# A change to a kernel

A Trainium2 kernel in Tile. Each change is traced through the code before it is run; then its result is given, and at the end why.

## The inputs

From the reference program:

~~~python
D_MODEL = 1024
BATCH = 1
SEQ = 256
DEPTH = 2
N_HEADS = 16
HEAD_DIM = D_MODEL // N_HEADS
ROPE_DIM = HEAD_DIM // 4
ROPE_THETA = 500000.0
ATTN_SCALE = HEAD_DIM ** -0.5
DILATED_PAIRS = ((128, 1), (512, 4), (2048, 16))
N_DIL = len(DILATED_PAIRS)
BAND_BLOCK = 128
MOBA_BLOCK = 256
MOBA_TOPK = 3
MOBA_QCHUNK = 128
D_FF = 2816
CONV_WIDTH = 3
RMS_EPS = 1e-6
N_LAYERS_A = (DEPTH + 1) // 2
N_LAYERS_B = DEPTH // 2
kernel_name = "hybrid_dilated_moba_convffn"
_drawn_inputs = setup_inputs
def setup_inputs(seed: int = 0) -> dict:
    key = jax.random.key(seed)
    ks = jax.random.split(key, 16)
    hd_all = N_HEADS * HEAD_DIM
    def w(k, shape, fan_in):
        return jax.random.normal(k, shape, jnp.float32) * fan_in ** -0.5
    def gain(k, shape):
        return 1.0 + 0.1 * jax.random.normal(k, shape, jnp.float32)
    return {
        'x': jax.random.normal(ks[0], (BATCH, SEQ, D_MODEL), jnp.float32),
        'attn_norm': gain(ks[1], (DEPTH, D_MODEL)),
        'a_w_qkv': w(ks[2], (N_LAYERS_A, D_MODEL, 3 * N_DIL * hd_all), D_MODEL),
        'a_q_norm': gain(ks[3], (N_LAYERS_A, N_DIL, HEAD_DIM)),
        'a_k_norm': gain(ks[4], (N_LAYERS_A, N_DIL, HEAD_DIM)),
        'a_w_o': w(ks[5], (N_LAYERS_A, hd_all, D_MODEL), hd_all),
        'b_w_qkv': w(ks[6], (N_LAYERS_B, D_MODEL, 3 * hd_all), D_MODEL),
        'b_q_norm': gain(ks[7], (N_LAYERS_B, HEAD_DIM)),
        'b_k_norm': gain(ks[8], (N_LAYERS_B, HEAD_DIM)),
        'b_w_o': w(ks[9], (N_LAYERS_B, hd_all, D_MODEL), hd_all),
        'ffn_norm': gain(ks[10], (DEPTH, D_MODEL)),
        'ffn_w_up': w(ks[11], (DEPTH, D_MODEL, 2 * D_FF), D_MODEL),
        'ffn_conv_w': w(ks[12], (DEPTH, CONV_WIDTH, 2 * D_FF), CONV_WIDTH),
        'ffn_conv_b': 0.01 * jax.random.normal(ks[13], (DEPTH, 2 * D_FF), jnp.float32),
        'ffn_w_down': w(ks[14], (DEPTH, D_FF, D_MODEL), D_FF),
    }
def setup_inputs(seed=0):
    import zlib
    import numpy as np
    out = dict(_drawn_inputs(seed))
    spreads = {}
    factors = {'a_q_norm': 2.836,
     'a_k_norm': 2.823,
     'b_q_norm': 3.488,
     'b_k_norm': 3.897,
     'ffn_conv_b': 5.261}
    for name, (base, spread) in spreads.items():
        noise = np.random.default_rng([zlib.crc32(name.encode()), seed]).standard_normal(out[name].shape)
        drawn = base * np.exp(spread * noise) if base else spread * noise
        out[name] = __import__('jax').numpy.asarray(drawn.astype(out[name].dtype))
    for name, factor in factors.items():
        out[name] = (out[name] * factor).astype(out[name].dtype)
    return out
~~~

## The kernel

This version passes the check below. Parts that the changes do not touch are left out, as marked.

~~~python
from contextlib import ExitStack
import numpy as np
import concourse.bass as bass
import concourse.tile as tile
from concourse import mybir
from concourse.masks import make_identity
from concourse._compat import with_exitstack
F32 = mybir.dt.float32
F32R = mybir.dt.float32r
I32 = mybir.dt.int32
AF = mybir.ActivationFunctionType
ALU = mybir.AluOpType
AX = mybir.AxisListType
P = 128
D = 1024
S = 256
NH = 16
HD = 64
NG = 3
DFF = 2816
NFB = DFF // P
PK = 8 + 128 + 128 + 2 * 8 * NFB
EPS = 1e-6
HS = 4
SW = HS * HD
NSEC = NH // HS
NEG = -1.0e30
PAIRS = ((128, 1), (512, 4), (2048, 16))
RAW, WB, QB, TB, AHEAD = 6, 8, 5, 5, 5
WARM, GN = 8, 16
LATE = 12
PUMPS = (0, 0, 0, 1, 1, 1, 1, 1, 1, 1, 1, 1, 1, 0, 1, 1)
PART_TURNS = 72
PART = {"step_A": 0, "step_C": 1, "step_B": 2, "step_T": 3, "transpose": 4}, {"step_A": 0, "step_C": 1}
PLANS = (19, 19), (19, 19), (16, 24)
EARLY_TURNS = (39, 55, 173)
DELAYS = ((1, 2, 5), (1, 2, 6)), ((0, 0, 5), (4, 6, 10)), ((0, 0, 6), (5, 7, 11)), ((0, 2, 2), (1, 2, 2))
LATER = (0, 1), (2, 3)
C_TURN = (39, 35, 33)
V_TURN = {3: (0, 2), 1: (0, 3)}
OUT_UNITS = ((0, 0), (0, 1), (1, 0), (1, 1), (0, 2), (1, 2), (0, 3), (1, 3))
OUT_ORDER = (((1, (0, 0), (0, 1)), (1, (1, 0), (1, 1), (0, 2)), (2, (0, 3)), (0, (1, 2)), (1, (0, 4)), (0, (0, 5)), (0, (0, 6)),
              (0, (0, 7)), (0, (1, 3)), (1, (1, 4)), (0, (1, 5)), (1, (1, 6)), (0, (1, 7))),
             ((1, (0, 0)), (1, (0, 1)), (1, (0, 2)), (1, (0, 3)), (1, (1, 0)), (1, (1, 1)), (1, (1, 2)), (1, (0, 4)), (1, (0, 5)), (1, (0, 6)),
              (1, (0, 7)), (1, (1, 3)), (1, (1, 4)), (0, (1, 5)), (1, (1, 6)), (0, (1, 7))))
def r32(ap):
    return ap.bitcast(F32)
class Stream:
    def __init__(self, nc, pool, srcs):
        self.nc, self.pool, self.srcs = nc, pool, srcs
        self.raw, self.parts = [], []
        self.taken = self.free = self.done = 0
        self.gone = set()
    def load(self, n=RAW):
        while len(self.raw) < min(len(self.srcs), self.done + n):
            src = self.srcs[len(self.raw)]
            t = self.pool.tile(list(src.shape), F32, name="raw", bufs=RAW)
            if len(src.shape) > 3 and src.shape[2] > 1:
                for i in range(src.shape[1]):
                    self.nc.sync.dma_start(t[:, i], src[:, i])
            else:
                self.nc.sync.dma_start(t, src)
            self.raw.append(t)
    def half(self, k):
        i, h = divmod(k, 2)
        raw = self.raw[i]
        if h == 0:
            self.parts.append([self.pool.tile(list(raw.shape), F32R, name=n, bufs=WB) for n in ("whi", "wlo")])
# ... lines 69 to 78 left out
    def start(self, n=1):
        for _ in range(n):
            if len(self.parts) < min(len(self.srcs), self.free + WB):
                raw = self.raw[len(self.parts)]
                hi = self.pool.tile(list(raw.shape), F32R, name="whi", bufs=WB)
                lo = self.pool.tile(list(raw.shape), F32R, name="wlo", bufs=WB)
                self.nc.scalar.activation(hi, raw, AF.Copy)
                self.parts.append((hi, lo))
    def finish(self, n=WB, end=None):
        while self.done < (len(self.parts) if end is None else end) and n > 0:
            n -= 1
            hi, lo = self.parts[self.done]
            self.nc.vector.tensor_sub(lo, self.raw[self.done], r32(hi))
            self.done += 1
            self.load()
    def pump(self, n=1):
        self.start(n)
        self.finish()
    def take(self, n):
        while len(self.parts) < self.taken + n:
            k = len(self.parts)
            self.pump()
            assert len(self.parts) > k
        self.taken += n
        self.finish(self.taken - self.done)
        return [(i, *self.parts[i]) for i in range(self.taken - n, self.taken)]
    def release(self, *units):
        self.gone.update(u[0] for u in units)
        while self.free in self.gone:
            self.free += 1
@with_exitstack
def trunk_kernel(ctx, tc, x, a_w_qkv, a_w_o, b_w_qkv, b_w_o, ffn_norm, ffn_w_up, ffn_w_down, pack, mask_a, mask_b,
                 x_t, out):
    nc = tc.nc
    cp = ctx.enter_context(tc.tile_pool(name="cp", bufs=1))
    wp = ctx.enter_context(tc.tile_pool(name="wp", bufs=1))
    bp = ctx.enter_context(tc.tile_pool(name="bp", bufs=1))
    sp = ctx.enter_context(tc.tile_pool(name="sp", bufs=1))
    ps = ctx.enter_context(tc.tile_pool(name="ps", bufs=1, space=bass.MemoryType.PSUM))
    ctx.enter_context(tc.manual_schedule())
    def qkv_cols(w, k0, nk, c0, n, stride):
        row = w.shape[1]
        return bass.AP(tensor=w.tensor, offset=w.offset + k0 * P * row + c0,
                       ap=[[row, P], [P * row, nk], [stride, n], [1, SW]])
    def qkv_units(w, ng):
        h3 = ng * NH * HD
        for sec in range(NSEC):
            opening = ng == 3 and sec == 0
            if opening:
                yield from (bass.AP(tensor=w.tensor, offset=w.offset + k * P * w.shape[1],
# ... lines 129 to 139 left out
    def out_units(w):
        wv = w.rearrange("(k p) n -> p k n", p=P)
        for n, u in OUT_UNITS:
            yield wv[:, 2 * u:2 * u + 2, n * 512:(n + 1) * 512]
    NPAIR = NFB // 2
    NT = 3
    def downs_after(f, j, e):
        bs = (2 * f - 4, 2 * f - 3)
        if not e or f not in range(2, NPAIR - NT + 2):
            return ()
        return bs[j:j + 1] if f > 2 else bs if j else ()
# ... lines 151 to 163 left out
    ws = Stream(nc, wp, [u for l, (q, ng, o) in enumerate(((a_w_qkv[0], NG, a_w_o[0]), (b_w_qkv[0], 1, b_w_o[0])))
                         for it in (qkv_units(q, ng), out_units(o), ffn_units(l)) for u in it])
    now = [0]
    first, pre, mid, post = {}, {}, {}, {}
    def at(table, dt, fn, *args):
        table.setdefault(now[0] + dt, []).append((fn, args))
    def turn(fn, pump=2, crowded=False, hold=False):
        t = now[0]
        end = ws.done if hold else len(ws.parts) if t >= LATE else None
        n = min(pump, 1 if len(ws.parts) - ws.taken >= AHEAD else 2)
        if not crowded:
            ws.start(n)
        if t - 1 in EARLY_TURNS:
            ws.finish()
        for f, a in first.pop(t, ()):
            f(*a)
        ws.finish(1, end)
        for f, a in pre.pop(t, ()):
            f(*a)
        if crowded:
            ws.start(n)
        ws.finish(end=end)
        if fn is not None:
            fn()
        if t in EARLY_TURNS:
            ws.start(2)
        late = post.pop(t, [])
        part = PART[t >= PART_TURNS]
        late.sort(key=lambda fa: part.get(fa[0].__name__, len(part)))
        for f, a in late:
            f(*a)
        for f, a in post.pop(t, ()):
            f(*a)
        now[0] += 1
    xg = cp.tile([P, GN + 2 * D], F32, name="xr")
    gn = xg[:, 0:GN].rearrange("p (l k) -> p l k", l=2)
    xr = xg[:, GN:].rearrange("p (c n) -> p c n", c=2)
    x_T = xg[:, GN:].rearrange("p (k t) -> p k t", t=S)
    def warm_table(func):
        nc.scalar.activation(sp.tile([P, 1], F32, name="wt", bufs=1), ones, func)
    def gain_row(l):
        g = bp.tile([P, D], F32, name="kT", bufs=QB)
        nc.gpsimd.dma_start(g, ffn_norm[l:l + 1, :].to_broadcast([P, D]))
        return g
    def load_T(k, nk):
        cols = slice(GN + k * S if k else 0, GN + (k + nk) * S)
        nc.sync.dma_start(xg[:, cols], x_t[:, cols])
    load_T(0, 1)
    plain = bp.tile([P, 512], F32, name="qk", bufs=5)
    nc.vector.memset(plain[:, 0:P], 1.0)
    warm = ps.tile([P, 512], F32, name="S", bufs=4)
    for i in range(WARM):
        nc.tensor.matmul(warm[:, 0:P], plain[:, 0:P], plain[:, 0:P], start=True, stop=True)
    draft = bp.tile([P, 512], F32, name="qk", bufs=5)[:, 0:P]
    make_identity(nc, draft)
    ident_r = cp.tile([P, P], F32R, name="ident")
    nc.vector.tensor_copy(ident_r, draft)
    ident = r32(ident_r)
    ones = cp.tile([P, 1], F32, name="ones")
    nc.gpsimd.memset(ones, 1.0)
    mhalf = cp.tile([P, 2 * HS], F32, name="mhalf")
# ... lines 225 to 229 left out
    pk = bp.tile([P, 768], F32, name="pT", bufs=4)
    nc.sync.dma_start(pk[:, 0:264], pack[:, 0:264])
    taps = cp.tile([P, PK - 264], F32, name="taps")
    mA = bp.tile([P, 768], F32, name="mask", bufs=1)
# ... lines 234 to 237 left out
    CG = cp.tile([P, 2, 4, 2, 16], F32, name="CG")
    SG = cp.tile([P, 2, 4, 2, 16], F32, name="SG")
    gqk = cp.tile([P, 4], F32, name="gqk")
    def gain_tables(l, eng):
        tab, m0, m1 = ((tabs[0], 0, 6), (tabs[1], 6, 8))[l]
        for c in range(2):
            n = m1 - m0
            g = gbf[:, m0:m1]
            o = CG[:, c].rearrange("p g j d -> p (g j) d")[:, m0:m1]
            eng.tensor_mul(o, tab[:, c, 0:1, :].to_broadcast([P, n, 16]), g)
            o = SG[:, c].rearrange("p g j d -> p (g j) d")[:, m0:m1]
            eng.tensor_mul(o[:, :, 0:8], tab[:, c, 1:2, 0:8].to_broadcast([P, n, 8]), g[:, :, 8:16])
            eng.tensor_mul(o[:, :, 8:16], tab[:, c, 1:2, 8:16].to_broadcast([P, n, 8]), g[:, :, 0:8])
    def key_gains():
        nc.gpsimd.tensor_mul(gqk, gcol[:, 0, :], gcol[:, 1, :])
        nc.gpsimd.tensor_scalar(gqk, gqk, HD ** -0.5, None, op0=ALU.mult)
        nc.gpsimd.memset(gqk[0:16, :], HD ** -0.5)
        nc.gpsimd.memset(gqk[64:80, :], HD ** -0.5)
    def rsqrt_pool(ssq, scale, eps, keep=None, eng=nc.gpsimd):
        n = ssq.shape[-1]
        v = sp.tile([P, 2 * HS], F32, name="rs_v", bufs=2)[:, 0:n]
        eng.tensor_scalar(v, ssq, scale, eps, op0=ALU.mult, op1=ALU.add)
        y = sp.tile([P, 2 * HS], F32, name="rs_y", bufs=4)[:, 0:n] if keep is None else keep
        nc.gpsimd.tensor_tensor(y, v, mhalf[:, 0:n], op=ALU.pow)
        return y
    class Norm:
        def __init__(self, dst, c):
            self.dst, self.c = dst, c
            self.acc = sp.tile([P, 2], F32, name="nacc", bufs=2)
        def square(self, h):
            junk = sp.tile([P, 512], F32, name="sq", bufs=2)
            nc.scalar.activation(junk, xr[:, self.c, h * 512:(h + 1) * 512], AF.Square,
                                 accum_out=self.acc[:, h:h + 1])
        def flip(self, src, name="acc", bufs=3):
            t = ps.tile([P, 512], F32, name=name, bufs=bufs)
            for k in range(4):
                nc.tensor.transpose(t[:, k * P:(k + 1) * P], src[:, k * P:(k + 1) * P], ident)
            return t
    class FullNorm(Norm):
        def __init__(self, dst, c, gain):
            super().__init__(dst, c)
            self.gain = gain
        def scale(self):
            ssq = sp.tile([P, 1], F32, name="rn_s", bufs=4)
            nc.gpsimd.tensor_add(ssq, self.acc[:, 0:1], self.acc[:, 1:2])
            r = rsqrt_pool(ssq, 1.0 / D, EPS, sp.tile([P, 1], F32, name="rn_r", bufs=4))
            self.xn = []
            if self.c:
                ws.finish(1)
            for h in range(2):
                xn = bp.tile([P, 512], F32, name="qk", bufs=5)
                sl = slice(h * 512, (h + 1) * 512)
                nc.vector.scalar_tensor_tensor(xn, xr[:, self.c, sl], r, self.gain[:, sl], op0=ALU.mult, op1=ALU.mult)
                self.xn.append(xn)
        def transpose(self, h):
            split_T(self.dst, h * 4, 4, self.c, self.flip(self.xn[h]))
    class LateNorm(Norm):
        def __init__(self, dst, c, gain):
            super().__init__(dst, c)
            self.gain = gain
        def scale(self):
            self.ssq = sp.tile([P, 1], F32, name="rn_s", bufs=4)
            nc.gpsimd.tensor_add(self.ssq, self.acc[:, 0:1], self.acc[:, 1:2])
            self.offset()
            self.factor()
        def offset(self):
            self.eps = sp.tile([P, 1], F32, name="rn_e", bufs=4)
            nc.gpsimd.tensor_scalar(self.eps, self.ssq, EPS / D, EPS * EPS, op0=ALU.mult, op1=ALU.add)
        def factor(self):
            self.r = rsqrt_pool(self.ssq, 1.0 / D, EPS, sp.tile([P, 1], F32, name="rn_r", bufs=4))
        def transpose(self, h):
            xg = bp.tile([P, 512], F32, name="qk", bufs=5)
            t = self.flip(xr[:, self.c, h * 512:(h + 1) * 512], "S", 4)
            g = self.gain[:, h * 4:h * 4 + 4, None].to_broadcast([P, 4, P])
            nc.vector.tensor_mul(xg.rearrange("p (k t) -> p k t", t=P), t.rearrange("p (k t) -> p k t", t=P), g)
            split_T(self.dst, h * 4, 4, self.c, xg)
    class FirstNorm:
        def __init__(self, dst, gain):
            self.dst, self.gain, self.sq = dst, gain, []
            self.ssq, self.e = (sp.tile([P, 2], F32, name=n, bufs=1) for n in ("rn_s2", "rn_e2"))
        def split(self, k):
            hi, lo, g = self.dst[:, k, 0], self.dst[:, k, 1], self.gain[:, k:k + 1]
            nc.scalar.activation(hi, x_T[:, k], AF.Copy, scale=g)
            nc.vector.scalar_tensor_tensor(lo, x_T[:, k], g, r32(hi), op0=ALU.mult, op1=ALU.subtract)
        def square(self, k):
            sq = bp.tile([P, 2, S], F32, name="qk", bufs=5)
            nc.scalar.activation(sq, x_T[:, k:k + 2], AF.Square)
            self.sq.append(sq)
            if k % 4:
                a, b = self.sq[-2:]
                nc.vector.tensor_add(a, a, b)
                if k == 6:
                    nc.vector.tensor_add(self.sq[0], self.sq[0], a)
        def fold(self):
            nc.vector.tensor_add(self.sq[0][:, 0], self.sq[0][:, 0], self.sq[0][:, 1])
        def sums(self):
            acc = ps.tile([P, 512], F32, name="S", bufs=4)
            for c in range(2):
                nc.tensor.matmul(acc[:, c:c + 1], self.sq[0][:, 0, c * P:(c + 1) * P], ones, start=True, stop=True)
            nc.scalar.activation(self.ssq, acc[:, 0:2], AF.Copy)
            nc.gpsimd.tensor_scalar(self.e, self.ssq, EPS / D, EPS * EPS, op0=ALU.mult, op1=ALU.add)
        def factors(self):
            self.rt = rsqrt_pool(self.ssq, 1.0 / D, EPS, sp.tile([P, 2], F32, name="rn_r2", bufs=1))
        def of(self, c):
            return FirstChunk(self, c)
    class FirstChunk:
        def __init__(self, both, c):
            self.both, self.c = both, c
            self.eps = both.e[:, c:c + 1]
        @property
        def r(self):
            return self.both.rt[:, self.c:self.c + 1]
    def split_T(dst, k0, nk, c, src_ps, spread=False, parts="hl"):
        if spread:
            d = dst[:, k0:k0 + nk].rearrange("p k j (i a c) -> p j c k a i", a=2, c=2)[:, :, c]
            hi, lo = d[:, 0], d[:, 1]
            s = src_ps[:, 0:nk * P].rearrange("p (k a i) -> p k a i", a=2, i=64)
        else:
            cs = slice(c * P, (c + 1) * P)
            hi, lo = dst[:, k0:k0 + nk, 0, cs], dst[:, k0:k0 + nk, 1, cs]
            s = src_ps[:, 0:nk * P].rearrange("p (k t) -> p k t", t=P)
# ... lines 359 to 362 left out
    def new_T():
        return cp.tile([P, 8, 2, S], F32R, name="xT", bufs=2)
    def new_acc():
        return ps.tile([P, 512], F32, name="acc", bufs=3)
    def mm3(acc, T, k, c, hi, lo, first, last):
        cs = slice(c * P, (c + 1) * P)
        nc.tensor.matmul(acc, T[:, k, 0, cs], hi, start=first, stop=False)
        nc.tensor.matmul(acc, T[:, k, 1, cs], hi, start=False, stop=False)
        nc.tensor.matmul(acc, T[:, k, 0, cs], lo, start=False, stop=last)
    def attention(xT, norms, ng, g0, mask):
        dil = ng == 3
        moff = 3 * P if dil else P
        aT = new_T()
        def product(done, bank=None):
            box = {}
            def part(c, u):
                def go():
                    if c == 0:
                        box[u] = ws.take(2)
                    if u == 0:
                        box["acc", c] = new_acc() if bank is None or c else ps.tile([P, 512], F32, name=bank, bufs=4)
                    for i, (_, hi, lo) in enumerate(box[u]):
                        if i == 1:
                            for f, a in mid.pop(now[0], ()):
                                f(*a)
                        for kk in range(2):
                            k = (u + i) * 2 + kk
                            mm3(box["acc", c], xT, k, c, hi[:, kk].rearrange("p j n -> p (j n)"),
                                lo[:, kk].rearrange("p j n -> p (j n)"), k == 0, k == 7)
                    if c == 1:
                        ws.release(*box[u])
                    if u == 2:
                        done(c, box["acc", c])
                return go
            for c in range(2):
                for u in (0, 2):
                    yield part(c, u)
        def opening(dones):
            accs = []
            def part(k):
                def go():
                    if k == 0:
                        accs.extend([new_acc(), new_acc()] if g == 0 else
                                    [new_acc(), ps.tile([P, 512], F32, name="O", bufs=1)] for g in range(2))
                    unit, = ws.take(1)
                    for g in range(2):
                        if g == 1:
                            for f, a in mid.pop(now[0], ()):
                                f(*a)
                        hi, lo = (w[:, g].rearrange("p j n -> p (j n)") for w in unit[1:])
                        for i, w in ((0, hi), (1, hi), (0, lo)):
                            for c in range(2):
                                nc.tensor.matmul(accs[g][c], xT[:, k, i, c * P:(c + 1) * P], w,
                                                 start=(k == 0 and i == 0 and w is hi), stop=(k == 7 and w is lo))
                    ws.release(unit)
                    if k == 7:
                        for g in range(2):
                            for c in range(2):
                                dones[g](c, accs[g][c], LATER[g][c])
                return go
            for k in range(8):
                yield part(k)
        def qk_block(sec, g, res, rq):
            res.append(None)
            def done(c, acc, late=None):
                qk = bp.tile([P, 512], F32, name="qk", bufs=5)
                if late is None:
                    squares(acc, c, qk)
                nc.scalar.activation(qk, acc, AF.Copy)
                if late is not None:
                    at(post, late, squares, qk, c, qk)
            def squares(src, c, qk):
                sq = sp.tile([P, 512], F32, name="sq", bufs=2)
                nc.scalar.activation(sq, src, AF.Square)
                at(first, 1, head_sums, c, qk, sq)
            def head_sums(c, qk, sq):
                ssq = sp.tile([P, 8], F32, name="qssq", bufs=2)
                nc.vector.tensor_reduce(ssq, sq.rearrange("p (h d) -> p h d", d=HD), axis=AX.X, op=ALU.add)
                t4 = qk.rearrange("p (j h d) -> p j h d", j=2, d=HD)
                ra = sp.tile([P, 2, HS, 16], F32, name="ra", bufs=1)
                rb = sp.tile([P, 2, HS, 16], F32, name="rb", bufs=1)
                cg = CG[:, c, g0 + g]
                sg = SG[:, c, g0 + g]
                nc.vector.tensor_mul(ra, t4[:, :, :, 0:16], cg[:, :, None, :].to_broadcast([P, 2, HS, 16]))
                rs = rsqrt_pool(ssq, 1.0 / HD, norms[c].eps, eng=nc.vector)
                for lo_, hi_ in ((0, 8), (8, 0)):
                    nc.vector.tensor_mul(rb[:, :, :, lo_:lo_ + 8], t4[:, :, :, hi_:hi_ + 8],
                                         sg[:, :, None, lo_:lo_ + 8].to_broadcast([P, 2, HS, 8]))
                nc.vector.tensor_add(t4[:, :, :, 0:16], ra, rb)
                at(first, 1, factors, c, qk, rs)
            def factors(c, qk, rs):
                h0 = 0 if dil else HS
                if not dil:
                    rq[c] = rs
                t3 = qk.rearrange("p (h d) -> p h d", d=HD)[:, h0:]
                nc.vector.tensor_mul(t3, t3, rs[:, h0:, None].to_broadcast([P, 8 - h0, HD]))
                if dil and sec and (sec < NSEC - 1 or g < 2):
                    at(post, 0, move, c, qk)
                else:
                    at(post, 2 if dil and sec == 0 else 1, transpose, c, qk, ident)
            def move(c, qk):
                moved = bp.tile([P, 512], F32R, name="qk", bufs=5)
                nc.gpsimd.dma_start(r32(moved), qk)
                at(post, 3, transpose, c, moved, ident_r)
            def transpose(c, qk, one):
                if c == 0:
                    if dil and g > 0:
                        res[g] = [bp.tile([P, 2, 2, P], F32R, name="t0", bufs=TB) for _ in range(2)]
                    elif dil:
                        res[g] = [bp.tile([P, 2, 2, S], F32R, name="kT", bufs=QB) for _ in range(2)]
                    else:
                        res[g] = (bp.tile([P, 2, 2, P], F32R, name="t0", bufs=TB),
                                  bp.tile([P, 2, 2, P], F32R, name="t0", bufs=TB),
                                  bp.tile([P, 2, 2, S], F32R, name="kT", bufs=QB))
                tp = ps.tile([P, 512], F32, name="S", bufs=4) if dil and (sec == 0 and g < 2 or sec == NSEC - 1 and g == c == 1) else new_acc()
                for i in range(4):
                    to = tp[:, i * P:(i + 1) * P]
                    nc.tensor.transpose(to if one is ident else to.bitcast(F32R), qk[:, i * P:(i + 1) * P], one)
                q = tp[:, 0:2 * P].rearrange("p (r t) -> p r t", r=2)
                k = tp[:, 2 * P:4 * P].rearrange("p (r t) -> p r t", r=2)
                gk = gqk[:, g0 + g:g0 + g + 1]
                cs = slice(c * P, (c + 1) * P)
                copies, subs = [], []
                def plain(t0):
                    copies.extend(((r32(t0[:, 0]), q, 1.0), (r32(t0[:, 1]), k, gk)))
                def split(hi, lo, src, scale):
                    copies.append((hi, src, 1.0 if scale is None else scale))
                    subs.append((hi, lo, src, scale))
                if dil and g > 0:
                    plain(res[g][c])
                elif dil:
                    qT, kT = res[g]
                    split(kT[:, :, 0, cs], kT[:, :, 1, cs], k, gk)
# ... lines 496 to 503 left out
                for o, src, scale in copies:
                    nc.scalar.activation(o, src, AF.Copy, scale=scale)
                at(first, 1, second_parts, subs)
            def second_parts(subs):
                for hi, lo, src, scale in subs:
                    if scale is None:
                        nc.vector.tensor_sub(lo, src, r32(hi))
                    else:
                        nc.vector.scalar_tensor_tensor(lo, src, scale, r32(hi), op0=ALU.mult, op1=ALU.subtract)
            return done
        def new_v():
            return bp.tile([P, 2, SW], F32, name="v2", bufs=5)
        def v_first(res):
            def done(c, acc):
                rt = norms[c].r
                t = res[c][1] if res[c] else new_v()
                res[c] = [bp.tile([P, SW], F32, name="v1", bufs=4), t]
                nc.scalar.activation(res[c][0], acc[:, 0:SW], AF.Copy, scale=rt)
                for a in range(2):
                    r = slice(a * 64, (a + 1) * 64)
                    nc.scalar.activation(t[r, a], acc[r, SW:2 * SW], AF.Copy, scale=rt[r])
            yield from product(done)
        def v_last(both):
            def done(c, acc):
                rt = norms[c].r
                if not dil:
                    t = new_v()
                    nc.scalar.activation(t, acc.rearrange("p (s n) -> p s n", s=2), AF.Copy, scale=rt)
                for i, res in enumerate(both):
                    if not dil:
                        res[c] = [t[:, i]]
                        continue
                    if not res[c]:
                        res[c] = [None, new_v()]
                    t = res[c][1]
                    for a in range(2):
                        r = slice(a * 64, (a + 1) * 64)
                        nc.scalar.activation(t[64 - a * 64:128 - a * 64, a], acc[r, i * SW:(i + 1) * SW], AF.Copy,
                                             scale=rt[r])
            yield from product(done)
        O, weights, starts, box_of = {}, {}, [], {}
        def step_A(sec, c, heads, qkT, v, rq):
            n = 3 * P if dil else (c + 1) * P
            cs = slice(c * P, (c + 1) * P)
            banks = [ps.tile([P, 512], F32, name="S", bufs=4) for _ in range(len(heads) if dil else 2)]
            place = [(banks[i], 0) if dil else (banks[i % 2], i // 2 * n) for i in range(len(heads))]
            todo = [(s2, o, slice(h % 2 * HD, h % 2 * HD + HD), h // 2) for (s2, o), h in zip(place, heads)]
            pairs = [todo[i:i + 2] for i in range(0, len(heads), 2)]
            for two in pairs:
                if not dil and c == 0:
                    t0 = qkT[0][0]
                    for s2, o, rows, pr in two:
# ... lines 556 to 563 left out
            for two in pairs if dil else ():
                for a in range(2):
                    r = slice(a * 64, (a + 1) * 64)
                    for j in range(2):
                        t = qkT[1 + (a + j) % 2][c]
                        for s2, o, rows, pr in two:
                            oj = o + S + j * 64
                            nc.tensor.matmul(s2[r, oj:oj + 64], r32(t[rows, 0, pr, r]), r32(t[rows, 1, pr, r]),
                                             start=True, stop=True)
            if dil:
                sm, st = [], []
                de, dr, dt = DELAYS[sec][c]
                moved = [] if sec < NSEC - 1 else None
                for i in (0, 2):
                    if de == 0:
                        step_E(c, heads, rq, place, n, slice(i, i + 2), sm, st)
                    else:
                        at(pre if i and sec < NSEC - 1 else first, de, step_E, c, heads, rq, place, n, slice(i, i + 2), sm, st)
                if de == 0:
                    ws.finish(2)
                if dr == 0:
                    step_R(heads, sm, st, n, moved)
                elif sec == 1:
                    at(post, dr - 1, at, first, 1, step_R, heads, sm, st, n, moved)
                else:
                    at(first, dr, step_R, heads, sm, st, n, moved)
                at(post, dt, step_T, sec, c, heads, v, sm, n, moved)
                return
            end = sec == NSEC - 1
            d0, d1 = (0, 1) if end else (0, 2) if sec == 1 else (1, 2)
            steps = [(d, slice(i, i + k), [], []) for d, i, k in (((d0, 0, 2), (d1, 2, 2)) if c else ((0, 0, 4),))]
            for d, hs, sm, st in steps:
                if sec in (1, 2) and c == 0:
                    step_E(c, heads, rq, place, n, slice(0, HS), sm, st)
                else:
                    at(first, d + 1, step_E, c, heads[hs], rq, place[hs], n, slice(0, len(heads[hs])), sm, st)
                at(post, d + (3 if end else 2), step_T, sec, c, heads[hs], v, sm, n, None)
            for d, hs, sm, st in steps:
                if sec == 1 and c == 0:
                    at(post, d + 1, at, first, 1, step_R, heads[hs], sm, st, n, None)
                    continue
                mine = first.setdefault(now[0] + d + 2, [])
                mine.insert(len(mine) if end else 0, (step_R, (heads[hs], sm, st, n, None)))
        def step_B(*args):
            step_A(*args)
        def step_E(c, heads, rq, place, n, part, sm, st):
            if not st:
                st.extend(sp.tile([P, 4], F32, name=t, bufs=2) for t in ("den", "mx", "nbias"))
            den, mx, nb_ = st
            t = bp.tile([P, 768], F32, name="sm", bufs=2)
            these = range(len(heads))[part]
            sm.extend(t[:, i * n:(i + 1) * n] for i in range(len(these)))
            box_of[id(sm[-1])] = t
            for i in these:
                s2, o = place[i]
                nc.vector.tensor_tensor_reduce(
                    out=sm[i], in0=s2[:, o:o + n], in1=mask[:, c * moff:c * moff + n],
                    op0=ALU.add, op1=ALU.max, scale=1.0, scalar=-3.0e38, accum_out=mx[:, i:i + 1])
            if dil:
                nc.vector.tensor_scalar_mul(nb_[:, part], mx[:, part], -1.0)
            else:
                f = rq[c][:, heads[these[0]]:heads[these[-1]] + 1]
                nc.vector.scalar_tensor_tensor(nb_[:, part], mx[:, part], -1.0, f, op0=ALU.mult, op1=ALU.mult)
            for i in these:
                nc.scalar.activation(sm[i], sm[i], AF.Exp, bias=nb_[:, i:i + 1],
                                     scale=1.0 if dil else rq[c][:, heads[i]:heads[i] + 1], accum_out=den[:, i:i + 1])
        def step_R(heads, sm, st, n, moved):
            den = st[0]
            rd = sp.tile([P, 4], F32, name="rd", bufs=2)
            nc.vector.reciprocal(rd[:, 0:len(heads)], den[:, 0:len(heads)])
            for i in range(len(heads)):
                nc.vector.tensor_scalar(sm[i], sm[i], rd[:, i:i + 1], None, op0=ALU.mult)
            if moved is not None:
                at(post, 0, step_M, sm, n, moved)
        def step_M(sm, n, moved):
            for i in range(0, len(sm), 2):
                t = bp.tile([P, 768], F32R, name="pL", bufs=2)
                moved.extend(t[:, j * n:(j + 1) * n] for j in range(2))
                nc.gpsimd.dma_start(r32(t), box_of[id(sm[i + 1])])
        def step_T(sec, c, heads, v, sm, n, moved):
            src, one = (sm, ident) if moved is None else (moved, ident_r)
            tot = n * len(heads)
            Tp = [ps.tile([P, 512], F32, name="S", bufs=4) for _ in range((tot + 511) // 512)]
            for b in range(tot // P):
                o = b % 4 * P
                i = b * P % n
                to = Tp[b // 4][:, o:o + P]
                nc.tensor.transpose(to if moved is None else to.bitcast(F32R), src[b * P // n][:, i:i + P], one)
            early = heads[-1] == HS - 1 and (sec == NSEC - 1 and not c if dil else sec != 2 and c)
            at(first if early else pre, 1, step_V, sec, c, heads, v, Tp, tot, early)
        def step_V(sec, c, heads, v, Tp, tot, early):
            pT = [bp.tile([P, 768], F32, name="pT", bufs=4) for _ in range((tot + 767) // 768)]
            cuts = sorted({*range(0, tot, 512), *range(0, tot, 768)}) + [tot]
            for o, e in zip(cuts, cuts[1:]):
                nc.scalar.activation(pT[o // 768][:, o % 768:o % 768 + e - o], Tp[o // 512][:, o % 512:o % 512 + e - o], AF.Copy)
            whole = sec < NSEC - 1 or not dil
            key = sec if whole else (sec, c)
            held = weights.pop(key, []) + [(c, heads, pT, v)]
            if heads[-1] < HS - 1 and whole or whole and c == 0:
                weights[key] = held
            else:
                at(post, starts[sec] + C_TURN[sec] - now[0] if whole and dil else 0 if early else 1, step_C, sec, held)
        def step_C(sec, held):
            for c, heads, pT, v in held:
                if heads[0] == 0:
                    both = c and O.get((sec, 0)) is not None and held[0][0] == 0
                    O[sec, c] = O[sec, 0] if both else ps.tile([P, 2, S], F32, name="O", bufs=1)
                nblk = 3 if dil else c + 1
                for i in range(0, len(heads), 2):
                    blocks = [(b, slice(0, P), v[b][0]) for b in range(2 if dil else nblk)]
                    if dil:
                        blocks[1:1] = [(2, slice(a * 64, a * 64 + 64), v[c][1][:, a]) for a in range(2)]
                    for n, (b, q, vb) in enumerate(blocks):
                        for j, h in enumerate(heads[i:i + 2]):
                            o, p = h // 2 * P, ((i + j) * nblk + b) * P % 768
                            t = pT[((i + j) * nblk + b) * P // 768]
                            nc.tensor.matmul(O[sec, c][j * HD:(j + 1) * HD, c, o + q.start:o + q.stop],
                                             vb[:, h * HD:(h + 1) * HD], t[:, p + q.start:p + q.stop],
                                             start=(n == 0), stop=(n == len(blocks) - 1))
                if heads[-1] == HS - 1:
                    args = aT, sec * 2, 2, c, O[sec, c][:, c], dil
                    if dil and sec == NSEC - 1 and not c:
                        at(first, 1, split_T, *args, "h")
                        at(post, 2, split_T, *args, "l")
                    elif dil:
                        at(first, 1, split_T, *args)
                    else:
                        soon = first.setdefault(now[0] + 1, [])
                        soon.insert(len(soon) if sec == 1 else c, (split_T, (*args, "h")))
                        at(first if sec == NSEC - 1 else post, (2, 3, 2, 1)[sec], split_T, *args, "l")
        if dil:
            plan, odd, begin = ([(s, c, (0, 1, 2, 3)) for c, s in enumerate(p)] for p in PLANS)
            last = [(13, 0, (0, 1, 2, 3)), (16, 1, (0, 1, 2, 3))]
        else:
            begin, odd, plan, last = ([(s, 0, (0, 1, 2, 3)), (s + d, 1, (0, 1, 2, 3))] for s, d in ((8, 0), (5, 2), (8, 0), (7, 3)))
        pumps = PUMPS if dil else (2, 0, 0, 2, 1, 2)
        vs = [[None, None] for _ in range(NSEC)]
        for sec in range(NSEC):
            qk, v, rq = [], vs[sec], {}
            starts.append(now[0])
            for s, c, heads in last if sec == NSEC - 1 else begin if sec == 0 else odd if sec % 2 else plan:
                at(post, s, step_B if dil and c and sec in (1, 2) else step_A, sec, c, heads, qk, v, rq)
            dones = [qk_block(sec, g, qk, rq) for g in range(ng)]
            if dil and sec == 0:
                gens = [opening(dones), product(dones[2], "S")]
            else:
                gens = [product(d) for d in dones]
            gens += [v_first(v)] if dil else []
            gens += [v_last(vs[sec // 2 * 2:sec // 2 * 2 + 2])] if sec in V_TURN[ng] else []
            fns = [fn for gen in gens for fn in gen]
            if sec == 0:
                fns[0:5] = [fns[i] for i in (range(5) if dil else (0, 1, 4, 2, 3))]
            for i, fn in enumerate(fns):
                turn(fn, pumps[i] if sec == 0 and i < len(pumps) else 2, dil and sec == NSEC - 1 and i > 12)
        return aT
    def out_proj(l, aT, dst):
# ... lines 720 to 722 left out
        def piece(*idx):
            def go():
                for c, i in idx:
# ... lines 726 to 729 left out
                    if u == 0:
                        acc[c, n] = ps.tile([P, 512], F32, name="S" if c and n else "acc", bufs=4 if c and n else 3)
# ... lines 732 to 745 left out
            return go
        for pump, *idx in OUT_ORDER[l]:
            turn(piece(*idx), pump, l == 0, idx[-1] == (1, 7))
        at(mid, 1, norms[1].transpose, 0)
        at(post, 1, norms[1].transpose, 1)
    def ffn(xT, l, end):
# ... lines 752 to 754 left out
        st0 = [{"acc": ps.tile([P, 512], F32, name="S", bufs=4)} for _ in range(2)]
        box = {}
        def first_up(c, i):
            def go():
# ... lines 759 to 762 left out
                for k in range(4 * i, 4 * i + 4):
                    if k % 4 == 2:
                        for f, a in mid.pop(now[0], ()):
                            f(*a)
                    _, hi, lo = box[i][k // 2 % 2]
# ... lines 768 to 771 left out
                if i == 1:
                    u = bp.tile([P, 512], F32, name="qk", bufs=5)
# ... lines 774 to 776 left out
        def flip(c, u):
            for j in range(2):
                for e in range(2):
                    o = e * S + c * P
                    nc.tensor.transpose(st0[j]["acc"][:, o:o + P], u[:, j * S + e * P:j * S + e * P + P], ident)
            if c == 1:
                for j in range(2):
                    st0[j]["t"] = bp.tile([P, 512], F32, name="qk", bufs=5)
                    at(pre, 1 + 2 * j, conv, 0, j, st0[j])
        banks = [0]
        def up_bank():
            banks[0] += 1
            return ps.tile([P, 512], F32, name="O", bufs=1) if banks[0] % 4 == 2 else new_acc()
        def wide(acc, hi, ks):
            for k in ks:
                nc.tensor.matmul(acc, hi[:, k], xT[:, k].rearrange("p j t -> p (j t)"),
                                 start=(k == 0), stop=(k == 7 and ks[0] == 1))
        def up(f, j, e, st):
            def go():
                unit, = ws.take(1)
                if e == 0:
                    st["t"] = bp.tile([P, 512], F32, name="qk", bufs=5)
                    st["acc"] = bp.tile([P, 768], F32, name="sm", bufs=2)[:, 0:512]
# ... lines 800 to 805 left out
                for k in range(8):
                    nc.tensor.matmul(acc[:, S:2 * S], lo[:, k], xT[:, k, 0], start=False, stop=(k == 7 and e == 0))
                if e == 1:
                    wide(acc, hi, range(1, 8))
                ws.release(unit)
                at(first, 1, join, e, acc, st)
                if e == 1:
                    at(first if f == NPAIR - 1 and j else pre, 1, conv, f, j, st)
            return go
        def join(e, acc, st):
            small = bp.tile([P, 768], F32, name="pT", bufs=4)[:, 0:S]
            nc.scalar.activation(small, acc[:, S:2 * S], AF.Copy)
            nc.vector.tensor_add(st["acc"][:, e * S:(e + 1) * S], acc[:, 0:S], small)
        def conv(f, j, st):
# ... lines 820 to 829 left out
            if j == 0:
                at(first, 1, nc.scalar.activation, t, t, AF.Silu)
                acts[f] = t
            else:
                g = acts[f]
                nc.vector.tensor_mul(g, g, t)
                acts[f] = bp.tile([P, 2, 512], F32R, name="kT", bufs=QB)
                at(first, 1, parts_of, acts[f], g)
        def parts_of(ah, g):
            nc.scalar.activation(ah[:, 0], g, AF.Copy)
            at(first, 1, nc.vector.tensor_sub, ah[:, 1], g, r32(ah[:, 0]))
        PAUSE = (1, 1, 1, NFB - 3)
        def down(b, c, ns=(0, 1), piece=None):
            f, e = divmod(b, 2)
            cs = slice(e * S + c * P, e * S + (c + 1) * P)
            if not dacc:
                dacc.extend([ps.tile([P, 512], F32, name="S", bufs=4) for _ in range(2)] for _ in range(2))
            if b not in dw:
                dw[b] = ws.take(1)[0]
            _, hi, lo = dw[b]
            pieces = [(dacc[c][n], slice(n * 512, (n + 1) * 512), b == 0, b == NFB - 1 or (l, c, n, b) == PAUSE) for n in ns]
            for o, sl, start, stop in [piece] if piece else pieces:
                nc.tensor.matmul(o, acts[f][:, 0, cs], hi[:, sl], start=start, stop=False)
                nc.tensor.matmul(o, acts[f][:, 1, cs], hi[:, sl], start=False, stop=False)
                nc.tensor.matmul(o, acts[f][:, 0, cs], lo[:, sl], start=False, stop=stop)
            if c == 1 and ns and ns[-1] == 1:
                ws.release(dw[b])
        def downs(b):
            def go():
                for c in range(2):
                    down(b, c)
            return go
# ... lines 862 to 872 left out
        def tail(c, bs, ns):
            def go():
                for b in bs:
                    down(b, c, ns)
                if bs[-1] == NFB - 1:
                    for n in ns:
                        end(c, n, dacc[c][n])
            return go
        def rest_of(n):
            sl = slice(n * 512, (n + 1) * 512)
            nc.vector.tensor_add(xr[:, 1, sl], dacc[1][n], xr[:, 1, sl])
        def last(bs, n):
            def go():
                for c0, o in ((n * 512, ps.tile([P, 512], F32, name="O", bufs=1)), (n * 512 + S, new_acc())):
                    for b in bs:
                        down(b, 1, (), (o[:, 0:S], slice(c0, c0 + S), b == bs[0], b == bs[-1]))
                    end(1, n, o[:, 0:S], c0)
                ws.release(*(dw[b] for b in bs))
            return go
        for pump, c, b, *ns in ((1, 0, 0, 0, 1), (1, 0, 2, 0, 1), (0, 1, 0, 0, 1), (2, 0, 4, 0), (1, 0, 4, 1),
                                (0, 1, 2, 0, 1), (0, 1, 4, 0), (0, 1, 4, 1)):
            if l == 1 and c == 1 and ns == [1]:
                turn(last(rest[b:b + 2], 1))
            else:
                turn(tail(c, rest[b:b + 2], ns), pump)
            if l == 1 and c == 1 and b == 2:
                rest_of(1)
    xT = new_T()
    norm = FirstNorm(xT, gn[:, 0])
    norms = [norm.of(c) for c in range(2)]
    def ready(n):
        for h in range(2):
            n.transpose(h)
    nc.scalar.activation(sp.tile([P, 512], F32, name="sq", bufs=2)[:, 0:P], ident, AF.Copy)
    for k in range(8):
        norm.split(k)
        ws.half(2 * k)
        ws.half(2 * k + 1)
        if k > 2 and k % 2:
            norm.square(k - 3)
    norm.square(6)
# ... lines 914 to 922 left out
    mB = bp.tile([P, 768], F32, name="mask", bufs=1)
# ... lines 924 to 930 left out
    def end0(c, n, acc):
        sl = xr[:, c, n * 512:(n + 1) * 512]
        nc.vector.tensor_add(sl, acc, sl)
        norms2[c].square(n)
        if n == 1:
            norms2[c].scale()
            if c == 0:
                at(post, 1, ready, norms2[0])
    ffn(xT, 0, end0)
    at(first, 2, ready, norms2[1])
    at(post, 2, warm_table, AF.Exp)
    aT = attention(xT2, norms2, 1, 3, mB)
    xT = new_T()
    out_proj(1, aT, xT)
    def end1(c, n, acc, c0=None):
        c0 = n * 512 if c0 is None else c0
        sl = slice(c0, c0 + acc.shape[-1])
        nc.vector.tensor_add(xr[:, c, sl], acc, xr[:, c, sl])
        nc.sync.dma_start(out[0, c * P:(c + 1) * P, sl], xr[:, c, sl])
    ffn(xT, 1, end1)
_INS = ["x", "a_w_qkv", "a_w_o", "b_w_qkv", "b_w_o", "ffn_norm", "ffn_w_up", "ffn_w_down"]
def _transposed(x, norm):
    return np.concatenate([_gains(norm), x[0][_classes()].reshape(S, 8, P).transpose(2, 1, 0).reshape(P, 8 * S)], 1)
def _gains(norm):
    return norm.reshape(-1, P).T
def _rope():
    f = np.float32
    inv = f(500000.0) ** (-np.arange(0, 16, 2, dtype=f) / f(16))
    ang = np.arange(S, dtype=f)[:, None] * inv.astype(f)[None, :]
    cos, sin = np.cos(ang).astype(f), np.sin(ang).astype(f)
    return np.stack([np.concatenate([cos, cos], 1), np.concatenate([-sin, sin], 1)], 1)
def _pack(a_q_norm, a_k_norm, b_q_norm, b_k_norm, ffn_conv_w, ffn_conv_b):
    g = np.stack([np.concatenate([a_q_norm[0], b_q_norm]), np.concatenate([a_k_norm[0], b_k_norm])])
    col = np.tile(g.transpose(2, 0, 1).reshape(HD, 8), (2, 1))
    rope = _rope().reshape(S, 32)
    tab = [r.reshape(2, P, 32).transpose(1, 0, 2).reshape(P, 64) for r in (rope[_classes()], rope)]
    rows = np.broadcast_to(g[:, :, 0:16].transpose(1, 0, 2).reshape(1, 128), (P, 128))
    taps = np.concatenate([ffn_conv_w, ffn_conv_b[:, None]], 1).reshape(2, 4 * 2 * NFB, P)
    return np.concatenate([col, *tab, rows, taps[0].T, taps[1].T], 1)
def _classes():
    return np.concatenate([np.arange(r, S, 4) for r in (0, 2, 1, 3)])
def _constants():
# ... lines 973 to 979 left out
    for c in range(2):
        q = o[c * P:(c + 1) * P]
        mask_a.append(ms[0][q][:, o])
        A, B = q[:64], q[64:]
# ... lines 984 to 988 left out
def kernel(**inputs):
# ... lines 990 to 992 left out
    arrays, args = {}, []
# ... lines 994 to 996 left out
    for name in _INS + list(more):
        a = np.ascontiguousarray(more[name] if name in more else inputs[name])
        arrays[f"in_{name}_dram"] = a
        args.append(nc.dram_tensor(f"in_{name}_dram", a.shape, mybir.dt.from_np(a.dtype), kind="ExternalInput").ap())
    args.append(nc.dram_tensor("out_0_dram", (1, S, D), F32, kind="ExternalOutput").ap())
# ... lines 1002 to 1006 left out
~~~

## The check

Each version is built for the chip and then run in the instruction-level simulator with its race detector on. The run must end, and the outputs must be finite and agree with the reference within bounds. A version can fail by a data race, a semaphore race, a deadlock, NaN or inf, wrong values, a read of memory that it has not written, or a refusal by the build. The simulator fills memory that was never written with NaN and refuses most reads of bytes that still belong to an earlier tile. Tile gives a tile its slot at its first write; tiles of one tag take their slots in the order in which the code first writes them, while other ready work may be reordered; a deadlock over slots is found when the kernel is built.

## Change 1, to the kernel above

~~~diff
--- before.py
+++ after.py
@@ -34,12 +34,12 @@
 PART = {"step_A": 0, "step_C": 1, "step_B": 2, "step_T": 3, "transpose": 4}, {"step_A": 0, "step_C": 1}
 PLANS = (19, 19), (19, 19), (16, 24)
 EARLY_TURNS = (39, 55, 173)
-DELAYS = ((1, 2, 5), (1, 2, 6)), ((0, 0, 5), (4, 6, 10)), ((0, 0, 6), (5, 7, 11)), ((0, 2, 2), (1, 2, 2))
+DELAYS = ((1, 2, 5), (1, 2, 6)), ((0, 0, 5), (4, 6, 10)), ((0, 0, 6), (5, 7, 11)), ((0, 0, 1), (1, 2, 2))
 LATER = (0, 1), (2, 3)
-C_TURN = (39, 35, 33)
+C_TURN = (39, 35, 35, 19)
 V_TURN = {3: (0, 2), 1: (0, 3)}
 OUT_UNITS = ((0, 0), (0, 1), (1, 0), (1, 1), (0, 2), (1, 2), (0, 3), (1, 3))
-OUT_ORDER = (((1, (0, 0), (0, 1)), (1, (1, 0), (1, 1), (0, 2)), (2, (0, 3)), (0, (1, 2)), (1, (0, 4)), (0, (0, 5)), (0, (0, 6)),
+OUT_ORDER = (((1, (0, 0), (0, 1), (1, 0)), (1, (1, 1), (0, 2)), (2, (0, 3)), (0, (1, 2)), (1, (0, 4)), (0, (0, 5)), (0, (0, 6)),
               (0, (0, 7)), (0, (1, 3)), (1, (1, 4)), (0, (1, 5)), (1, (1, 6)), (0, (1, 7))),
              ((1, (0, 0)), (1, (0, 1)), (1, (0, 2)), (1, (0, 3)), (1, (1, 0)), (1, (1, 1)), (1, (1, 2)), (1, (0, 4)), (1, (0, 5)), (1, (0, 6)),
               (1, (0, 7)), (1, (1, 3)), (1, (1, 4)), (0, (1, 5)), (1, (1, 6)), (0, (1, 7))))
@@ -578,7 +578,7 @@
                     if de == 0:
                         step_E(c, heads, rq, place, n, slice(i, i + 2), sm, st)
                     else:
-                        at(pre if i and sec < NSEC - 1 else first, de, step_E, c, heads, rq, place, n, slice(i, i + 2), sm, st)
+                        at(pre if i and sec < NSEC - 1 else first, de, step_E, c, heads, rq, place, n, slice(i, i + 2), sm, st, sec == NSEC - 1)
                 if de == 0:
                     ws.finish(2)
                 if dr == 0:
@@ -606,11 +606,11 @@
                 mine.insert(len(mine) if end else 0, (step_R, (heads[hs], sm, st, n, None)))
         def step_B(*args):
             step_A(*args)
-        def step_E(c, heads, rq, place, n, part, sm, st):
+        def step_E(c, heads, rq, place, n, part, sm, st, spare=False):
             if not st:
                 st.extend(sp.tile([P, 4], F32, name=t, bufs=2) for t in ("den", "mx", "nbias"))
             den, mx, nb_ = st
-            t = bp.tile([P, 768], F32, name="sm", bufs=2)
+            t = bp.tile([P, 768], F32, name="pT", bufs=4) if spare else bp.tile([P, 768], F32, name="sm", bufs=2)
             these = range(len(heads))[part]
             sm.extend(t[:, i * n:(i + 1) * n] for i in range(len(these)))
             box_of[id(sm[-1])] = t
@@ -656,13 +656,12 @@
             cuts = sorted({*range(0, tot, 512), *range(0, tot, 768)}) + [tot]
             for o, e in zip(cuts, cuts[1:]):
                 nc.scalar.activation(pT[o // 768][:, o % 768:o % 768 + e - o], Tp[o // 512][:, o % 512:o % 512 + e - o], AF.Copy)
-            whole = sec < NSEC - 1 or not dil
-            key = sec if whole else (sec, c)
+            key = sec
             held = weights.pop(key, []) + [(c, heads, pT, v)]
-            if heads[-1] < HS - 1 and whole or whole and c == 0:
+            if heads[-1] < HS - 1 or c == 0:
                 weights[key] = held
             else:
-                at(post, starts[sec] + C_TURN[sec] - now[0] if whole and dil else 0 if early else 1, step_C, sec, held)
+                at(post, starts[sec] + C_TURN[sec] - now[0] if dil else 0 if early else 1, step_C, sec, held)
         def step_C(sec, held):
             for c, heads, pT, v in held:
                 if heads[0] == 0:
@@ -682,18 +681,15 @@
                                              start=(n == 0), stop=(n == len(blocks) - 1))
                 if heads[-1] == HS - 1:
                     args = aT, sec * 2, 2, c, O[sec, c][:, c], dil
-                    if dil and sec == NSEC - 1 and not c:
-                        at(first, 1, split_T, *args, "h")
-                        at(post, 2, split_T, *args, "l")
-                    elif dil:
-                        at(first, 1, split_T, *args)
+                    if dil:
+                        at(first, 2 if sec == NSEC - 2 else 1, split_T, *args)
                     else:
                         soon = first.setdefault(now[0] + 1, [])
                         soon.insert(len(soon) if sec == 1 else c, (split_T, (*args, "h")))
                         at(first if sec == NSEC - 1 else post, (2, 3, 2, 1)[sec], split_T, *args, "l")
         if dil:
             plan, odd, begin = ([(s, c, (0, 1, 2, 3)) for c, s in enumerate(p)] for p in PLANS)
-            last = [(13, 0, (0, 1, 2, 3)), (16, 1, (0, 1, 2, 3))]
+            last = [(15, 0, (0, 1, 2, 3)), (15, 1, (0, 1, 2, 3))]
         else:
             begin, odd, plan, last = ([(s, 0, (0, 1, 2, 3)), (s + d, 1, (0, 1, 2, 3))] for s, d in ((8, 0), (5, 2), (8, 0), (7, 3)))
         pumps = PUMPS if dil else (2, 0, 0, 2, 1, 2)
@@ -702,7 +698,7 @@
             qk, v, rq = [], vs[sec], {}
             starts.append(now[0])
             for s, c, heads in last if sec == NSEC - 1 else begin if sec == 0 else odd if sec % 2 else plan:
-                at(post, s, step_B if dil and c and sec in (1, 2) else step_A, sec, c, heads, qk, v, rq)
+                at(post, s, step_B if dil and c and sec else step_A, sec, c, heads, qk, v, rq)
             dones = [qk_block(sec, g, qk, rq) for g in range(ng)]
             if dil and sec == 0:
                 gens = [opening(dones), product(dones[2], "S")]
~~~

### Trace

1. The hunks in order.
- `DELAYS[3][0]` goes from (0,2,2) to (0,0,1), which moves step_R and step_T of section 3, chunk 0 (tags sm, den, S).
- `C_TURN` goes from (39,35,33) to (39,35,35,19), which moves step_C of section 2 and gives section 3 an entry (tags O, pT, v1, v2).
- `OUT_ORDER[0]` moves piece (1,0) one turn earlier (tag acc, weight units).
- `step_E` gets `spare`, which takes a `pT` tile instead of `sm`.
- `step_V` drops the per-chunk key for section 3.
- `step_C` schedules one full split_T, at +2 for section 2 (aT, O).
- `last` goes from (13,16) to (15,15), and section 3's chunk 1 becomes step_B (S banks, mask).

2. Turn numbers of the dilated layer. Section 0 has opening 8 + product 4 + v_first 4 + v_last 4 = 20 turns. Section 1 has 16, section 2 has 20 and section 3 has 16. `starts` is 0, 20, 36, 56, and out_proj begins at turn 72, which agrees with `PART_TURNS = 72`. Both score steps of section 3 now sit in post of turn 71. Since 71 < 72, the first PART dict sorts them as step_A, step_C, step_B.

3. Are the operands of both score steps written by turn 71? Group 2 runs in turns 64 to 67. For chunk 1, done is at 67, head_sums at 68, factors at 69 and transpose in post of 70, with its ACT copies there. second_parts follows in first of 71. Group 1, chunk 1 has done at 63, move in post of 65 and transpose at 68. Group 0 ends earlier. Every q and k tile is therefore written before post of 71. Some score matmul lines of step_A are left out, but they cannot need a later tile of this section, because none exists.

4. Do two score steps in one turn exhaust the four "S" banks? step_A takes 4 banks for chunk 0. With de = 0 it calls step_E twice at once, and the `tensor_tensor_reduce` lines read all four. step_C follows, then step_B asks for 4 more. The last readers of the first four are DVE instructions already written, and they wait on step_A's matmuls. PE waits on DVE, and DVE waits on nothing later on PE. Chunk 0's `ws.finish(2)` subtracts units already started by ACT. There is no cycle.

5. The later S banks. Turn 72 first: step_E for chunk 1 (de = 1) reads its 4 banks, as `first` is used for both halves. Turn 72 post: step_T for chunk 0 has tot = 1536, so 3 banks. Turn 73 first: step_V for chunk 0 (early is true) reads them. Turn 73 post: step_T for chunk 1 takes 3 banks, one of the four being free and the rest released by that step_V. Turn 74 pre: step_V for chunk 1 reads them. out_proj's S bank for c = 1, n = 1 begins with piece (1,2), the fourth entry, at turn 75. The order holds.

6. Are the softmax values complete before step_T of chunk 0? dr = 0 calls step_R inside step_A, after both step_E calls have filled `sm` and `den` for heads 0 to 3. `moved` is None for section 3, so step_T at turn 72 reads `sm` with `ident`. For chunk 1, step_E is in first of 72, step_R in first of 73 and step_T in post of 73. Every reader comes after its writer in the code, and Tile places the cross-engine waits.

7. The `pT` tag with four slots. Section 2 has its scores at turn 55 with delays 6 and 11, so step_T is at 61 and 66 and step_V at 62 and 67, two tiles each. All four are held until step_C, now in post of 71 (36 + 35). The first spare request is in first of 72, after those matmuls are written. Chunk 1's step_E takes two tiles. step_V for chunk 0 at 73 takes the other two. step_V for chunk 1 at 74 needs two more, which are the spare tiles, last read by step_T in post of 73. All requests come after their releasing instructions. Could the old copy to pT on ACT block something PE needs? step_C at 71 waits for ACT work of turn 67 only.

8. Legality of the spare tile: [128,768] F32 in SBUF, two heads of n = 384 fill it exactly, and DVE writes it, ACT exponentiates it in place and PE transposes it. Shape and dtype match `sm`. The default `spare=False` serves the direct calls, which have de = 0 or belong to the other layer. The queued dilated call passes the extra argument as the last parameter. No new space is claimed, since the tag already has four slots of this size.

9. `sm`, `den`, `mx` and `nbias` with two slots. Section 2's chunk 1 runs step_E at 60, step_R at 62 and step_M right after, so all are finished with. Section 3's chunk 0 takes both sm slots at 71, and chunk 1 does not use that tag. The two `st` sets of section 3 fill the two small slots.

10. step_V and step_C keys. For section 3, chunk 0 stores `weights[3]`. At turn 74 chunk 1 pops it and schedules 56 + 19 - 74 = 1, so step_C is in post of 75 and not in the past. `held` has chunks 0 and 1, so `both` is true for c = 1 and one O tile of 512 fp32, one bank, serves both. Do the start flags harm chunk 0? The Trainium skill says on its PSUM page that a first matmul clears written bits, not data, over the bank and quadrants. Each chunk's head pair finishes its three blocks before the next pair starts, and heads j = 0 and 1 lie in different quadrants. Nothing open is cleared.

11. The O tag with one slot. Section 2 writes at 71 and split_T reads in first of 73. Section 3 writes at 75, after that read. Its split_T is in first of 76. The ffn users of O start after turn 84.

12. Does out_proj read aT before it is written? `OUT_UNITS[4]` and `[5]` have u = 2, which is section 2's k = 4, 5. The first such piece, (0,4), is the fifth entry, turn 76, and the write is at 73. `OUT_UNITS[6]` has u = 3, first at the seventh entry, turn 78, and the write is in first of 76. Pieces at turns 72 to 75 use u = 0 and 1 only.

13. The moved piece (1,0). Unit 0 is already taken by (0,0) in the same turn, and the take order by unit stays 0, 1, 2. The acc bank for c = 1, n = 0 is asked for at 72 and the third acc at 73. The earlier acc tiles are read by the transpose copies at 70 and by v_first's ACT copies at 71. Three acc banks suffice. The inner lines of `piece` are left out.

14. v tiles held longer. v1 has 4 slots: section 2's two live until step_C at 71, and section 3's two are written at 69 and 71. Section 1's pair went at step_C of turn 55. Section 3's v2 tiles come from v_last and the last v_first write is in fn of 71, so step_C at 75 finds all parts written. For v2, the sixth request at turn 55 stands before section 1's step_C in post of 55. It is untouched, and that step_C needs only earlier work, so the wait resolves.

15. The mask slot and the kT and t0 slots. mA's last read moves from turn 73 to 72, and chunk 1's q and k tiles are released at 71 rather than 72, so the slots' successors are no worse off. Chunk 0's tiles are released two turns later, yet still in the turn where chunk 1's go.

16. Weighing. No missing write, slot cycle or changed arithmetic was found, and every moved reader stays behind its writer. The riskiest new access is step_E's write into the `pT` tile at turn 72. It is closed by section 2's step_C in post of 71, and its reuse at turn 74 by step_T in post of 73. A residue of doubt lies in omitted lines that could schedule further `pT`, `acc` or `S` users in turns 71 to 76. The forecast is that the version passes.

Verdict before the run: it passes the check (chance of passing: 88 in 100).

### Result

The version passed the check.

## Why change 1 passed

A near version deadlocked:

~~~text
DeadlockException: Deadlock detected!
Tile sm_3020 (needed by I-3021, InstCustomDveAnt from kernel.py::619) is waiting for a slot of tag 'sm' (without tag= or offset=, a tile's tag is its name) of pool 'bp' (bufs=2); all of that tag's slots are held by sm_2918, sm_2924.
Tile raw_3087 (needed by I-3088, InstDMACopy from kernel.py::62) is waiting for a slot of tag 'raw' (without tag= or offset=, a tile's tag is its name) of pool 'wp' (bufs=6); all of that tag's slots are held by raw_2779, raw_2782, raw_2815, raw_2838, raw_2931, raw_2935.
[cut]
~~~

From that version to this one:

~~~diff
--- before.py
+++ after.py
@@ -579,5 +579,5 @@
                         step_E(c, heads, rq, place, n, slice(i, i + 2), sm, st)
                     else:
-                        at(pre if i and sec < NSEC - 1 else first, de, step_E, c, heads, rq, place, n, slice(i, i + 2), sm, st)
+                        at(pre if i and sec < NSEC - 1 else first, de, step_E, c, heads, rq, place, n, slice(i, i + 2), sm, st, sec == NSEC - 1)
                 if de == 0:
                     ws.finish(2)
@@ -607,9 +607,9 @@
         def step_B(*args):
             step_A(*args)
-        def step_E(c, heads, rq, place, n, part, sm, st):
+        def step_E(c, heads, rq, place, n, part, sm, st, spare=False):
             if not st:
                 st.extend(sp.tile([P, 4], F32, name=t, bufs=2) for t in ("den", "mx", "nbias"))
             den, mx, nb_ = st
-            t = bp.tile([P, 768], F32, name="sm", bufs=2)
+            t = bp.tile([P, 768], F32, name="pT", bufs=4) if spare else bp.tile([P, 768], F32, name="sm", bufs=2)
             these = range(len(heads))[part]
             sm.extend(t[:, i * n:(i + 1) * n] for i in range(len(these)))
~~~

The narrowest place is the `sm` tag with two slots. In section 3, chunk 0 has delay 0 at turn 71, so its two `step_E` calls take both. Its `step_T`, the last reader, is in post of turn 72. Chunk 1's `step_E` is in `first` of turn 72, ahead of it in the code. The argument `sec == NSEC - 1` sends that call to `pT`, whose four slots section 2's `step_C` gives back in post of turn 71.

The near version differs only there. It asked for `sm_3020` while `sm_2918` and `sm_2924` held both slots, likely chunk 0's pair. VectorE then stops before the following `ws.finish` subtractions. The transposes that would free `sm` need three S banks, and chunk 1's scores hold all four until the blocked `step_E` has read them. The raw slots stay held too, as the message's `raw_3087` line shows.

The kernel before the change escaped this: chunk 0's `step_T` was in post of turn 71 and chunk 1's `step_E` in `first` of turn 73. The deciding rule, from the message and the code, is that a slot request must not precede, on an in-order engine, work that the release needs.

On a chip. No chip run of this version is shown, and a pass in the simulator leaves that open.

The trace in hindsight. The forecast was right. Steps 7 and 9 decided it: chunk 1 uses `pT`, released at turn 71, and leaves `sm` alone. They did not spell out the cycle that `sm` would have made. Two false steps. Step 7 says "step_C at 71 waits for ACT work of turn 67 only"; it also reads chunk 0's `pT` tiles copied at turn 62 and the `v` tiles copied at turns 49 to 55, all earlier, so the conclusion stands. Step 14 also miscounts: the `v2` request at turn 55 is the eighth of the layer, and it is the sixth only among the tiles live at that point; the wait it describes is the same. Steps 3, 12 and 13 touched left-out lines of `step_A` and `piece`. The result settles in the simulator the doubt in step 16 about further `pT`, `acc` or `S` users.

To carry over. When two score steps are moved into the same or adjacent turns, count each tag's slots at every first write, and check that the last reader of the tile being replaced does not stand behind work that the waiting engine must still do.
